# Placement of the Vector engine's wait on the GpSimd convolution fills in the attention and projection block

A Trainium2 kernel in raw Bass, reviewed for correctness before it was run.

## The reference

~~~python
import math, functools
import jax, jax.numpy as jnp
from jax import lax
import numpy as np
D_MODEL = 1024
BATCH = 1
SEQ = 512
DEPTH = 1
DEC_BATCH = 8
DEC_SEQ = 4
PAST_LEN = 1024
PAGE_SIZE = 128
EPS = 1e-6
SSD_HEAD_DIM = 64
SSD_INNER = D_MODEL
SSD_HEADS = SSD_INNER // SSD_HEAD_DIM
SSD_GROUPS = 4
SSD_HPG = SSD_HEADS // SSD_GROUPS
SSD_STATE = 128
SSD_CONV = 4
SSD_CHUNK = 128
SSD_CONV_DIM = SSD_INNER + 2 * SSD_GROUPS * SSD_STATE
ATT_HEADS = 8
ATT_HEAD_DIM = 128
ATT_KV_HEADS = 2
ATT_GROUP = ATT_HEADS // ATT_KV_HEADS
IDX_HEADS = 8
IDX_DIM = 64
TOPK_MAX = 256
Q_BLOCK = 128
N_BUCKETS = 32
MAX_DISTANCE = 128
SC_WIDTH = D_MODEL
SC_KERNEL = 3
N_EXPERT_GROUPS = 4
EXPERTS_PER_GROUP = 8
N_EXPERTS = N_EXPERT_GROUPS * EXPERTS_PER_GROUP
EXPERT_FF = 256
TOP_K_EXPERTS = 2
IN_SIZES = (SSD_INNER, SSD_CONV_DIM, SSD_HEADS,
            ATT_HEADS * ATT_HEAD_DIM, ATT_KV_HEADS * ATT_HEAD_DIM, ATT_KV_HEADS * ATT_HEAD_DIM,
            IDX_HEADS * IDX_DIM, IDX_DIM, IDX_HEADS,
            SC_WIDTH, SC_WIDTH, SC_WIDTH,
            3 * D_MODEL)
N_IN = sum(IN_SIZES)
kernel_name = "hybrid_ssd_dsa_shortconv_hmoe_step"
F32 = jnp.float32
def rms_norm(x, w):
    xf = x.astype(F32)
    y = xf * lax.rsqrt(jnp.mean(xf * xf, axis=-1, keepdims=True) + EPS)
    return (y * w.astype(F32)).astype(x.dtype)
def ada_modulation(c, w, b):
    m = jax.nn.silu(c) @ w + b
    return jnp.split(m[:, None, :], 6, axis=-1)
def causal_dwconv(u, prev, w):
    k = w.shape[0]
    n = u.shape[1]
    full = jnp.concatenate([prev.astype(u.dtype), u], axis=1)
    out = sum(full[:, i:i + n] * w[i] for i in range(k))
    return out, full[:, full.shape[1] - (k - 1):]
def t5_bucket(dist):
    n = jnp.maximum(dist, 0)
    max_exact = N_BUCKETS // 2
    large = max_exact + (jnp.log(jnp.maximum(n, 1).astype(F32) / max_exact)
                         / math.log(MAX_DISTANCE / max_exact) * (N_BUCKETS - max_exact)).astype(jnp.int32)
    large = jnp.minimum(large, N_BUCKETS - 1)
    return jnp.where(n < max_exact, n, large)
def ssd_scan(x, dt, a, bm, cm, h0, chunk):
    b, l, g, j, p = x.shape
    n = bm.shape[-1]
    c = l // chunk
    dt = dt.astype(F32)
    adt = (dt * a).reshape(b, c, chunk, g, j)
    xdt = (x.astype(F32) * dt[..., None]).reshape(b, c, chunk, g, j, p)
    bm = bm.astype(F32).reshape(b, c, chunk, g, n)
    cm = cm.astype(F32).reshape(b, c, chunk, g, n)
    cs = jnp.cumsum(adt, axis=2)
    causal = jnp.tril(jnp.ones((chunk, chunk), dtype=bool))
    seg = cs[:, :, :, None] - cs[:, :, None, :]
    decay_ls = jnp.exp(jnp.where(causal[None, None, :, :, None, None], seg, -jnp.inf))
    cb = jnp.einsum('bclgn,bcsgn->bclsg', cm, bm)
    y_diag = jnp.einsum('bclsgj,bcsgjp->bclgjp', cb[..., None] * decay_ls, xdt)
    decay_to_end = jnp.exp(cs[:, :, -1:] - cs)
    chunk_states = jnp.einsum('bcsgn,bcsgj,bcsgjp->bcgjpn', bm, decay_to_end, xdt)
    chunk_decay = jnp.exp(cs[:, :, -1])
    def step(h, inp):
        st, dec = inp
        return h * dec[..., None, None] + st, h
    h_final, h_in = lax.scan(step, h0.astype(F32),
                             (jnp.moveaxis(chunk_states, 1, 0), jnp.moveaxis(chunk_decay, 1, 0)))
    h_in = jnp.moveaxis(h_in, 0, 1)
    y_off = jnp.einsum('bclgn,bcgjpn,bclgj->bclgjp', cm, h_in, jnp.exp(cs))
    return (y_diag + y_off).reshape(b, l, g, j, p), h_final
def ssd_mixer(z, xbc, dt_raw, conv_prev, h0, conv_w, conv_b, dt_bias, a_log, d_skip, norm_w):
    b, l, _ = z.shape
    xbc, conv_new = causal_dwconv(xbc, conv_prev, conv_w)
    xbc = jax.nn.silu(xbc + conv_b)
    xs, bm, cm = jnp.split(xbc, [SSD_INNER, SSD_INNER + SSD_GROUPS * SSD_STATE], axis=-1)
    dt = jax.nn.softplus(dt_raw.astype(F32) + dt_bias.astype(F32))
    a = -jnp.exp(a_log.astype(F32))
    chunk = SSD_CHUNK if l % SSD_CHUNK == 0 else l
    xs5 = xs.reshape(b, l, SSD_GROUPS, SSD_HPG, SSD_HEAD_DIM)
    y, h_final = ssd_scan(xs5, dt.reshape(b, l, SSD_GROUPS, SSD_HPG), a.reshape(SSD_GROUPS, SSD_HPG),
                          bm.reshape(b, l, SSD_GROUPS, SSD_STATE), cm.reshape(b, l, SSD_GROUPS, SSD_STATE),
                          h0.reshape(b, SSD_GROUPS, SSD_HPG, SSD_HEAD_DIM, SSD_STATE), chunk)
    y = y + d_skip.astype(F32).reshape(SSD_GROUPS, SSD_HPG, 1) * xs5.astype(F32)
    gy = (y.reshape(b, l, SSD_INNER) * jax.nn.silu(z.astype(F32))).reshape(b, l, SSD_GROUPS, -1)
    gy = gy * lax.rsqrt(jnp.mean(gy * gy, axis=-1, keepdims=True) + EPS)
    out = (gy.reshape(b, l, SSD_INNER) * norm_w.astype(F32)).astype(z.dtype)
    return out, conv_new, h_final.reshape(b, SSD_HEADS, SSD_HEAD_DIM, SSD_STATE).astype(z.dtype)
def indexer_topk(qi, wi, ki, q_pos, k_pos, topk):
    s = jax.nn.relu(jnp.einsum('bqhd,bld->bqlh', qi, ki).astype(F32) * IDX_DIM ** -0.5)
    score = jnp.einsum('bqlh,bqh->bql', s, wi.astype(F32)) * IDX_HEADS ** -0.5
    score = jnp.where(k_pos[None, None, :] <= q_pos[None, :, None], score, -jnp.inf)
    _, idx = lax.top_k(score, topk)
    return idx
def attend_selected(q, k_sel, v_sel, key_pos, q_pos, rel_bias):
    b, nq = q.shape[:2]
    nsel = k_sel.shape[2]
    qg = q.reshape(b, nq, ATT_KV_HEADS, ATT_GROUP, ATT_HEAD_DIM)
    logits = jnp.einsum('bqhgd,bqnhd->bqhgn', qg, k_sel).astype(F32) * ATT_HEAD_DIM ** -0.5
    dist = q_pos[None, :, None] - key_pos
    bias = rel_bias[t5_bucket(dist)].astype(F32)
    bias = bias.reshape(b, nq, nsel, ATT_KV_HEADS, ATT_GROUP).transpose(0, 1, 3, 4, 2)
    valid = (dist >= 0)[:, :, None, None, :]
    p = jax.nn.softmax(jnp.where(valid, logits + bias, -jnp.inf), axis=-1).astype(v_sel.dtype)
    out = jnp.einsum('bqhgn,bqnhd->bqhgd', p, v_sel)
    return out.reshape(b, nq, ATT_HEADS * ATT_HEAD_DIM)
def dsa_prompt(q, k, v, qi, ki, wi, rel_bias):
    b, s = q.shape[:2]
    topk = min(TOPK_MAX, s // 4)
    nb = s // Q_BLOCK
    k_pos = jnp.arange(s, dtype=jnp.int32)
    take = jax.vmap(lambda arr, ix: arr[ix])
    def blk(args):
        i, qb, qib, wib = args
        q_pos = i * Q_BLOCK + jnp.arange(Q_BLOCK, dtype=jnp.int32)
        idx = indexer_topk(qib, wib, ki, q_pos, k_pos, topk)
        return attend_selected(qb, take(k, idx), take(v, idx), idx, q_pos, rel_bias)
    to_blocks = lambda a: a.reshape(b, nb, Q_BLOCK, *a.shape[2:]).swapaxes(0, 1)
    out = lax.map(blk, (jnp.arange(nb, dtype=jnp.int32), to_blocks(q), to_blocks(qi), to_blocks(wi)))
    return out.swapaxes(0, 1).reshape(b, s, ATT_HEADS * ATT_HEAD_DIM)
def dsa_sample(q, k, v, qi, ki, wi, cache_k, cache_v, cache_kidx, page_table, rel_bias):
    b, n_new = q.shape[:2]
    past = page_table.shape[1] * PAGE_SIZE
    total = past + n_new
    topk = min(TOPK_MAX, total // 4)
    q_pos = past + jnp.arange(n_new, dtype=jnp.int32)
    k_pos = jnp.arange(total, dtype=jnp.int32)
    ki_past = cache_kidx[page_table].reshape(b, past, IDX_DIM).astype(ki.dtype)
    idx = indexer_topk(qi, wi, jnp.concatenate([ki_past, ki], axis=1), q_pos, k_pos, topk)
    in_past = (idx < past)[..., None, None]
    pidx = jnp.minimum(idx, past - 1)
    phys = jax.vmap(lambda pt, ix: pt[ix])(page_table, pidx // PAGE_SIZE)
    off = pidx % PAGE_SIZE
    nidx = jnp.clip(idx - past, 0, n_new - 1)
    take = jax.vmap(lambda arr, ix: arr[ix])
    k_sel = jnp.where(in_past, cache_k[phys, off].astype(k.dtype), take(k, nidx))
    v_sel = jnp.where(in_past, cache_v[phys, off].astype(v.dtype), take(v, nidx))
    return attend_selected(q, k_sel, v_sel, idx, q_pos, rel_bias)
def hier_moe(h, wg, we, w_gate, w_up, w_down):
    b, l, _ = h.shape
    pg = jax.nn.softmax((h @ wg).astype(F32), axis=-1)
    g_sel = jnp.argmax(pg, axis=-1)
    pg_sel = jnp.max(pg, axis=-1)
    fine = (h @ we).astype(F32).reshape(b, l, N_EXPERT_GROUPS, EXPERTS_PER_GROUP)
    gidx = jnp.broadcast_to(g_sel[..., None, None], (b, l, 1, EXPERTS_PER_GROUP))
    pf = jax.nn.softmax(jnp.take_along_axis(fine, gidx, axis=2)[:, :, 0], axis=-1)
    top_p, top_i = lax.top_k(pf, TOP_K_EXPERTS)
    wts = pg_sel[..., None] * top_p / jnp.sum(top_p, axis=-1, keepdims=True)
    expert_id = g_sel[..., None] * EXPERTS_PER_GROUP + top_i
    combine = jnp.sum(jax.nn.one_hot(expert_id, N_EXPERTS, dtype=F32) * wts[..., None], axis=-2).astype(h.dtype)
    gate = jnp.einsum('bld,edf->blef', h, w_gate)
    up = jnp.einsum('bld,edf->blef', h, w_up)
    act = jax.nn.silu(gate) * up * combine[..., None]
    return jnp.einsum('blef,efd->bld', act, w_down)
def parallel_mixer(h, lw, attend, ssm_conv_prev, ssm_h0, sc_conv_prev):
    b, l, _ = h.shape
    split_at = np.cumsum(IN_SIZES)[:-1].tolist()
    (z, xbc, dt_raw, q, k, v, qi, ki, wi, gb, gc, hv, gate_logits) = jnp.split(h @ lw['w_in'], split_at, axis=-1)
    y_a, ssm_conv_new, ssm_h = ssd_mixer(z, xbc, dt_raw, ssm_conv_prev, ssm_h0, lw['ssm_conv_w'], lw['ssm_conv_b'],
                                         lw['ssm_dt_bias'], lw['ssm_a_log'], lw['ssm_d'], lw['ssm_norm_w'])
    k = k.reshape(b, l, ATT_KV_HEADS, ATT_HEAD_DIM)
    v = v.reshape(b, l, ATT_KV_HEADS, ATT_HEAD_DIM)
    y_b = attend(q.reshape(b, l, ATT_HEADS, ATT_HEAD_DIM), k, v, qi.reshape(b, l, IDX_HEADS, IDX_DIM), ki, wi)
    u, sc_conv_new = causal_dwconv(gc * hv, sc_conv_prev, lw['sc_conv_w'])
    y_c = gb * u
    g_a, g_b, g_c = jnp.split(jax.nn.sigmoid(gate_logits), 3, axis=-1)
    merged = g_a * (y_a @ lw['w_out_ssm']) + g_b * (y_b @ lw['w_out_att']) + g_c * (y_c @ lw['w_out_sc'])
    return merged @ lw['w_o'], (k, v, ki, ssm_h, ssm_conv_new, sc_conv_new)
def layer_forward(x, c, lw, attend, ssm_conv_prev, ssm_h0, sc_conv_prev):
    shift1, scale1, gate1, shift2, scale2, gate2 = ada_modulation(c, lw['ada_w'], lw['ada_b'])
    h = rms_norm(x, lw['norm1_w']) * (1 + scale1) + shift1
    mix, new_state = parallel_mixer(h, lw, attend, ssm_conv_prev, ssm_h0, sc_conv_prev)
    x = x + gate1 * mix
    h = rms_norm(x, lw['norm2_w']) * (1 + scale2) + shift2
    x = x + gate2 * hier_moe(h, lw['router_group_w'], lw['router_expert_w'], lw['exp_w_gate'], lw['exp_w_up'], lw['exp_w_down'])
    return x, new_state
def setup_inputs(seed: int = 0) -> dict:
    key = jax.random.key(seed)
    ks = iter(jax.random.split(key, 40))
    nrm = lambda shape, scale: jax.random.normal(next(ks), shape, F32) * scale
    n_pages = PAST_LEN // PAGE_SIZE
    n_pool = (DEC_BATCH * n_pages * 5) // 4
    page_table = jax.random.permutation(next(ks), n_pool)[:DEC_BATCH * n_pages].reshape(DEC_BATCH, n_pages).astype(jnp.int32)
    dt0 = jnp.exp(jax.random.uniform(next(ks), (DEPTH, SSD_HEADS)) * (math.log(0.1) - math.log(1e-3)) + math.log(1e-3))
    return {
        'x_prompt': nrm((BATCH, SEQ, D_MODEL), 1.0),
        'x_sample': nrm((DEC_BATCH, DEC_SEQ, D_MODEL), 1.0),
        'c_prompt': nrm((BATCH, D_MODEL), 1.0),
        'c_sample': nrm((DEC_BATCH, D_MODEL), 1.0),
        'cache_k': nrm((DEPTH, n_pool, PAGE_SIZE, ATT_KV_HEADS, ATT_HEAD_DIM), 1.0),
        'cache_v': nrm((DEPTH, n_pool, PAGE_SIZE, ATT_KV_HEADS, ATT_HEAD_DIM), 1.0),
        'cache_kidx': nrm((DEPTH, n_pool, PAGE_SIZE, IDX_DIM), 1.0),
        'state_ssm': nrm((DEPTH, DEC_BATCH, SSD_HEADS, SSD_HEAD_DIM, SSD_STATE), 0.3),
        'state_ssm_conv': nrm((DEPTH, DEC_BATCH, SSD_CONV - 1, SSD_CONV_DIM), 1.0),
        'state_sc_conv': nrm((DEPTH, DEC_BATCH, SC_KERNEL - 1, SC_WIDTH), 1.0),
        'page_table': page_table,
        'ada_w': nrm((DEPTH, D_MODEL, 6 * D_MODEL), 0.5 * D_MODEL ** -0.5),
        'ada_b': nrm((DEPTH, 6 * D_MODEL), 0.01),
        'norm1_w': 1.0 + nrm((DEPTH, D_MODEL), 0.01),
        'norm2_w': 1.0 + nrm((DEPTH, D_MODEL), 0.01),
        'w_in': nrm((DEPTH, D_MODEL, N_IN), D_MODEL ** -0.5),
        'ssm_conv_w': nrm((DEPTH, SSD_CONV, SSD_CONV_DIM), SSD_CONV ** -0.5),
        'ssm_conv_b': nrm((DEPTH, SSD_CONV_DIM), 0.01),
        'ssm_dt_bias': dt0 + jnp.log(-jnp.expm1(-dt0)),
        'ssm_a_log': jnp.log(jax.random.uniform(next(ks), (DEPTH, SSD_HEADS), minval=1.0, maxval=16.0)),
        'ssm_d': 1.0 + nrm((DEPTH, SSD_HEADS), 0.1),
        'ssm_norm_w': 1.0 + nrm((DEPTH, SSD_INNER), 0.01),
        'sc_conv_w': nrm((DEPTH, SC_KERNEL, SC_WIDTH), SC_KERNEL ** -0.5),
        'rel_bias': nrm((N_BUCKETS, ATT_HEADS), 0.5),
        'w_out_ssm': nrm((DEPTH, SSD_INNER, D_MODEL), SSD_INNER ** -0.5),
        'w_out_att': nrm((DEPTH, ATT_HEADS * ATT_HEAD_DIM, D_MODEL), (ATT_HEADS * ATT_HEAD_DIM) ** -0.5),
        'w_out_sc': nrm((DEPTH, SC_WIDTH, D_MODEL), SC_WIDTH ** -0.5),
        'w_o': nrm((DEPTH, D_MODEL, D_MODEL), D_MODEL ** -0.5),
        'router_group_w': nrm((DEPTH, D_MODEL, N_EXPERT_GROUPS), D_MODEL ** -0.5),
        'router_expert_w': nrm((DEPTH, D_MODEL, N_EXPERTS), D_MODEL ** -0.5),
        'exp_w_gate': nrm((DEPTH, N_EXPERTS, D_MODEL, EXPERT_FF), D_MODEL ** -0.5),
        'exp_w_up': nrm((DEPTH, N_EXPERTS, D_MODEL, EXPERT_FF), D_MODEL ** -0.5),
        'exp_w_down': nrm((DEPTH, N_EXPERTS, EXPERT_FF, D_MODEL), EXPERT_FF ** -0.5),
        'final_norm_w': 1.0 + nrm((D_MODEL,), 0.01),
    }
def reference(x_prompt, x_sample, c_prompt, c_sample, cache_k, cache_v, cache_kidx, state_ssm, state_ssm_conv,
              state_sc_conv, page_table, ada_w, ada_b, norm1_w, norm2_w, w_in, ssm_conv_w, ssm_conv_b, ssm_dt_bias,
              ssm_a_log, ssm_d, ssm_norm_w, sc_conv_w, rel_bias, w_out_ssm, w_out_att, w_out_sc, w_o,
              router_group_w, router_expert_w, exp_w_gate, exp_w_up, exp_w_down, final_norm_w):
    xp, xs = x_prompt, x_sample
    bp = xp.shape[0]
    prompt_rows = [[] for _ in range(6)]
    sample_rows = [[] for _ in range(6)]
    prompt_attn = functools.partial(dsa_prompt, rel_bias=rel_bias)
    for l in range(DEPTH):
        lw = {'ada_w': ada_w[l], 'ada_b': ada_b[l], 'norm1_w': norm1_w[l], 'norm2_w': norm2_w[l], 'w_in': w_in[l],
              'ssm_conv_w': ssm_conv_w[l], 'ssm_conv_b': ssm_conv_b[l], 'ssm_dt_bias': ssm_dt_bias[l],
              'ssm_a_log': ssm_a_log[l], 'ssm_d': ssm_d[l], 'ssm_norm_w': ssm_norm_w[l], 'sc_conv_w': sc_conv_w[l],
              'w_out_ssm': w_out_ssm[l], 'w_out_att': w_out_att[l], 'w_out_sc': w_out_sc[l], 'w_o': w_o[l],
              'router_group_w': router_group_w[l], 'router_expert_w': router_expert_w[l],
              'exp_w_gate': exp_w_gate[l], 'exp_w_up': exp_w_up[l], 'exp_w_down': exp_w_down[l]}
        xp, st_p = layer_forward(
            xp, c_prompt, lw, prompt_attn,
            jnp.zeros((bp, SSD_CONV - 1, SSD_CONV_DIM), xp.dtype),
            jnp.zeros((bp, SSD_HEADS, SSD_HEAD_DIM, SSD_STATE), xp.dtype),
            jnp.zeros((bp, SC_KERNEL - 1, SC_WIDTH), xp.dtype))
        sample_attn = functools.partial(dsa_sample, cache_k=cache_k[l], cache_v=cache_v[l], cache_kidx=cache_kidx[l],
                                        page_table=page_table, rel_bias=rel_bias)
        xs, st_s = layer_forward(xs, c_sample, lw, sample_attn, state_ssm_conv[l], state_ssm[l], state_sc_conv[l])
        for i in range(6):
            prompt_rows[i].append(st_p[i])
            sample_rows[i].append(st_s[i])
    y_prompt = rms_norm(xp, final_norm_w)
    y_sample = rms_norm(xs, final_norm_w)
    k_p, v_p, kidx_p, ssm_p, ssm_conv_p, sc_conv_p = [jnp.stack(r) for r in prompt_rows]
    k_s, v_s, kidx_s, ssm_s, ssm_conv_s, sc_conv_s = [jnp.stack(r) for r in sample_rows]
    return (y_prompt, y_sample, k_p, v_p, kidx_p, ssm_p, ssm_conv_p, sc_conv_p,
            k_s, v_s, kidx_s, ssm_s, ssm_conv_s, sc_conv_s)
_drawn_inputs = setup_inputs
def setup_inputs(seed=0):
    import zlib
    import numpy as np
    out = dict(_drawn_inputs(seed))
    spreads = {}
    factors = {'cache_k': 8.15,
     'cache_kidx': 3.376,
     'norm1_w': 4.181,
     'norm2_w': 7.771,
     'ssm_conv_b': 11.56,
     'ssm_d': 5.34,
     'ssm_norm_w': 21.919,
     'rel_bias': 3.667,
     'final_norm_w': 175.109}
    for name, (base, spread) in spreads.items():
        noise = np.random.default_rng([zlib.crc32(name.encode()), seed]).standard_normal(out[name].shape)
        drawn = base * np.exp(spread * noise) if base else spread * noise
        out[name] = __import__('jax').numpy.asarray(drawn.astype(out[name].dtype))
    for name, factor in factors.items():
        out[name] = (out[name] * factor).astype(out[name].dtype)
    return out
~~~

## The kernel before

This version failed with a data race:

~~~text
RaceCondition: Single-core race (core 0)
READ(arena) without proper synchronization with prior op WRITE(arena) which is Pool instruction #101, but this READ is only synchronized with Pool instructions through #68.
Prior Instruction I-1529 :  PL Memset out=[dt.float32@arena_set+49152:[[53120, 128], [1, 2]]] mode=Const constant=0 
Current Instruction I-3985 : DVE TensorScalarPtr out=[dt.float32@arena_set+50276:[[53120, 128], [1, 560]]] in=[dt.float32@arena_set+49152:[[53120, 128], [1, 560]], dt.float32@arena_set+1918:[[53120, 128], [1, 1]]] op0=AluOpType.mult reverse0=False op1=AluOpType.bypass reverse1=False apply_transpose=False is_tensor_scalar_addr=False is_scalar_tensor_tensor=False is_tensor_tensor_scan=False negate_second_output=False  update:S[dve_link3]++1
~~~

Parts that the change does not touch are left out, as marked.

~~~python
from contextlib import ExitStack
import numpy as np
import concourse.bass as bass
from concourse import mybir
F32 = mybir.dt.float32
I32 = mybir.dt.int32
U32 = mybir.dt.uint32
ACT = mybir.ActivationFunctionType
ALU = mybir.AluOpType
AX = mybir.AxisListType.X
P = 128
D = 1024
DC = D // P
SEQ = 512
QT = SEQ // P
NB, NS = 8, 4
NEW = NB * NS
NT = SEQ + NEW
HALF = NT // 2
NSEQ = 1 + NB
PAGE = 128
PAGES = 8
PAST = PAGE * PAGES
POOL = 80
KEYS = PAST + NEW
H_ATT, DH, KV = 8, 128, 2
GRP = H_ATT // KV
H_IDX, D_IDX = 8, 64
TOPK_P, TOPK_S = min(256, SEQ // 4), min(256, (PAST + NS) // 4)
H_SSD, P_SSD, N_SSD, G_SSD = 16, 64, 128, 4
HPG = H_SSD // G_SSD
XBC = 16
K_SSD, K_SC = 4, 3
SEG_P, SEG_S = K_SSD - 1 + SEQ, K_SSD - 1 + NS
W_XB = SEG_P + NB * SEG_S
SSEG_P, SSEG_S = K_SC - 1 + SEQ, K_SC - 1 + NS
W_SC = SSEG_P + NB * SSEG_S
NE, FF = 32, 256
NG, EPG = 4, 8
NP = NE // 2
CAP = 64
ROUNDS = -(-(SEQ + NB * NS) // CAP)
HALF_TABLE = ROUNDS * CAP * NP
EPS = 1e-6
NEG_ADD = -1e30
NOT_KEY = -1e38
CHOSEN = -3e38
REL = 384
REL_TOP = 255
RING = 8
T_ADA = 0
T_KI = 16
T_QI = T_KI + 1
T_SMALL = T_QI + 4
T_K = T_SMALL + 1
T_V = T_K + 2
T_Q = T_V + 2
T_Z = T_Q + 8
T_SHORT = T_Z + 48 + 32
T_MERGE = T_SHORT + 16
T_O = T_MERGE + 32
T_END = T_O + 8
# ... lines 63 to 66 left out
O_Z, O_XBC, O_DT, O_Q, O_K, O_V, O_QI, O_KI, O_WI, O_GB, O_GC, O_HV, O_GATE = (
# ... lines 68 to 107 left out
CONST_AT = {}
# ... lines 109 to 112 left out
CONST_W = _at
PARAM_AT = {}
# ... lines 115 to 121 left out
PARAM_W = _at
# ... lines 123 to 141 left out
def build(nc, ins, outs):
    ctx = ExitStack()
    with ctx:
        in_use = []
        def sem(name):
            in_use.append(nc.alloc_semaphore(name=name))
# ... lines 148 to 153 left out
        A = Arena(ctx.enter_context(nc.sbuf_tensor("arena", [P, size], F32)), size)
# ... lines 155 to 193 left out
        psum = ctx.enter_context(nc.psum_tensor("psum", [P, 8, 512], F32))
# ... lines 195 to 197 left out
        rel_dram = nc.dram_tensor("rel_dram", [H_ATT, P, REL + 1], F32).ap()
        short_dram = nc.dram_tensor("short_dram", [8, P, NT], F32).ap()
# ... lines 200 to 268 left out
        page_tab = ctx.enter_context(nc.sbuf_tensor("page_tab", [1, NB * PAGES], I32))
# ... lines 270 to 274 left out
        IDX_UNITS = [(qt, h) for qt in range(1, QT) for h in range(H_IDX)]
        S_UNITS = [(kc, a) for kc in range(3) for a in range(2)]
        KC = [(0, 512), (512, 512), (1024, NEW)]
        with nc.Block() as block:
# ... lines 279 to 533 left out
            def _(dve):
# ... lines 535 to 563 left out
                for kc in range(3):
# ... lines 565 to 568 left out
                        dve.tensor_copy(score_s[:, at:at + w], src).then_inc(s_scopy, 1)
                    else:
                        dve.tensor_tensor(score_s[:, at:at + w], src, const("new_keys", NEW),
                                          ALU.add).then_inc(s_scopy, 1)
        s_ev3, s_fill, s_conv, s_silu, s_state, s_cgst, s_scd, s_top = (sem(n) for n in (
            "tile_out3", "conv_fill", "conv_ready", "silu_done", "conv_state_saved", "sc_state_saved",
            "sc_done", "top_step"))
        v_link3 = sem("dve_link3")
        yc = A.at(a_x, 8, NT)
        tsc = A.at(a_tmp, 2, 3, NT)
        cg = A.at(a_tmp + 3264, 2, W_SC)
        u_sc = A.at(a_tmp + 3264 + 2 * W_SC, W_SC - 2)
        a_ca = a_tmp + 3264 + 3 * W_SC
        cacc = A.at(a_ca, 2, W_XB - 3)
        conv_state = A.at(a_ca + 2 * (W_XB - 3), XBC, 27)
        sc_state = A.at(a_ca + 2 * (W_XB - 3) + XBC * 27, 8, 18)
        LX = W_XB - 3
        LS = W_SC - 2
        def seq_new(row, start, seg, lo, hi):
            return row[:, start:start + NB * seg].rearrange("p (b s) -> p b s", s=seg)[:, :, lo:hi]
        (s_qk, s_lg, s_max, s_exp, s_prob, s_pt4, s_ptout, s_pv, s_o) = (sem(n) for n in (
            "qk_ready", "logits_read", "max_ready", "exp_ready", "probs_ready", "probs_turned", "turned_out",
            "pv_ready", "att_out"))
        sp4 = A.at(a_q + 10 * NT, 3, 512)
        pt4 = A.at(a_q + 10 * NT + 1536, 512)
        a_st = a_q + 10 * NT + 2048
        nmax, esum = A.at(a_st, 32), A.at(a_st + 32, 32)
        s_mrow, s_mturn, s_modout = (sem(n) for n in (
            "modulation_rows", "modulation_turned", "modulation_out"))
        mrow = A.at(a_ca + 2 * (W_XB - 3) + XBC * 27 + 144, 512)
        A_UNITS = [(qt, h) for qt in range(QT) for h in range(H_ATT)]
        NU = len(A_UNITS)
        N_MAIN = 48
        with nc.Block() as block:
            @block.sync
            def _(sp):
                load_tiles(sp, T_Z + RING, T_SHORT + RING)
                sp.wait_ge(s_state, XBC)
                write(sp, outs["conv"], conv_state)
                sp.wait_ge(s_cgst, 8)
                write(sp, outs["sc_conv"], sc_state)
            @block.gpsimd
            def _(pool):
                for m in range(XBC):
                    pool.memset(xb[:, m, 0:3], 0.0)
                    last = pool.tensor_copy(
                        seq_new(xb[:, m, :], SEG_P, SEG_S, 0, 3),
                        param("conv_prev").rearrange("p (m b k) -> p m b k", b=NB, k=3)[:, m])
                last.then_inc(s_fill, 1)
                for i in range(2):
                    last = pool.memset(cg[:, i, 0:2], 0.0)
                last.then_inc(s_fill, 1)
                for m in range(XBC):
                    pool.wait_ge(s_ev3, 8 + m + 1)
                    pool.tensor_copy(conv_state[:, m, 0:3], xb[:, m, SEQ:SEQ + 3])
                    pool.tensor_copy(conv_state[:, m, 3:27].rearrange("p (b k) -> p b k", k=3),
                                     seq_new(xb[:, m, :], SEG_P, SEG_S, 4, 7)).then_inc(s_state, 1)
            @block.tensor
            def _(pe):
                def qk(k):
                    qt, h = A_UNITS[k]
                    if k >= 1:
                        pe.wait_ge(s_lg, k)
                    pe.matmul(psum[:, 4, 0:(qt + 1) * P], lhsT=qT[:, h, qt * P:qt * P + P],
                              rhs=kT[:, h // GRP, 0:(qt + 1) * P], start=True, stop=True).then_inc(s_qk, 1)
                def turn(k):
                    qt, h = A_UNITS[k]
                    pe.wait_ge(s_prob, k + 1)
                    if k >= 1:
                        pe.wait_ge(s_ptout, k)
                    for j in range(qt + 1):
                        mm = pe.transpose(psum[:, 5, j * P:j * P + P], sp4[:, k % 3, j * P:j * P + P],
                                          const("ident"))
                    mm.then_inc(s_pt4, 1)
                def pv(k):
                    qt, h = A_UNITS[k]
                    kv = h // GRP
                    pe.wait_ge(s_ptout, k + 1)
                    if k >= 1:
                        pe.wait_ge(s_o, k)
                    for j in range(qt + 1):
                        mm = pe.matmul(psum[:, 6, 0:P], lhsT=v_tok[:, j, kv * DH:kv * DH + DH],
                                       rhs=pt4[:, j * P:j * P + P], start=(j == 0), stop=(j == qt))
                    mm.then_inc(s_pv, 1)
                def modulation(g):
                    first = ada_tile(g)
                    for j in range(4):
                        tile_ready(pe, first + j)
                    if g:
                        pe.wait_ge(s_modout, g)
                    modulation_half(pe, first, 7, 0)
                    mm = modulation_half(pe, first, 7, 1)
                    mm.then_inc(w_used, 4)
                def modulation_turn(g):
                    pe.wait_ge(s_mrow, g + 1)
                    for q in range(4):
                        mm = pe.matmul(psum[:, 7, q * NSEQ:(q + 1) * NSEQ], lhsT=mrow[:, q * P:q * P + P],
                                       rhs=const("stack")[:, 0:NSEQ], start=True, stop=True)
                    mm.then_inc(s_mturn, 1)
                for u in range(N_MAIN):
                    if 3 <= u < NU + 3:
                        pv(u - 3)
                    if 2 <= u < NU + 2:
                        turn(u - 2)
                    if u < NU:
                        qk(u)
                    if u % 6 == 2 and u > 6:
                        modulation_turn(u // 6 - 1)
                    tile_ready(pe, main_tile(u))
                    if u >= 2:
                        pe.wait_ge(s_ev3, u - 1)
                    project(pe, main_tile(u), pair[u % 2], hT).then_inc(w_used, 1)
                    if u % 6 == 5:
                        modulation(u // 6)
                modulation_turn(7)
            @block.scalar
            def _(act):
                rest = SEQ - HALF
                def tile_out(u):
                    src = pair[u % 2]
                    act.wait_ge(w_used, main_tile(u) + 1)
                    if u < 8:
                        act.activation(halves(zT[:, u, :]), src, ACT.Copy).then_inc(s_ev3, 1)
                    elif u < 24:
                        m = u - 8
                        act.activation(xb[:, m, 3:3 + HALF], src[:, 0, :], ACT.Copy)
                        act.activation(xb[:, m, 3 + HALF:3 + SEQ], src[:, 1, 0:rest], ACT.Copy)
                        act.activation(seq_new(xb[:, m, :], SEG_P, SEG_S, 3, 7),
                                       src[:, 1, rest:HALF].rearrange("p (b t) -> p b t", t=NS),
                                       ACT.Copy).then_inc(s_ev3, 1)
                    else:
                        m, i = (u - 24) // 3, (u - 24) % 3
                        if m >= 2:
                            act.wait_ge(s_scd, m - 1)
                        act.activation(halves(tsc[:, m % 2, i, :]), src, ACT.Copy).then_inc(s_ev3, 1)
                def silu(j):
                    act.wait_ge(s_conv, j + 1)
                    act.wait_ge(s_state, j + 1)
                    act.activation(xb[:, j, 0:LX], cacc[:, j % 2, :], ACT.Silu).then_inc(s_silu, 1)
                for u in range(N_MAIN + 1):
                    if u:
                        tile_out(u - 1)
                    if 3 <= u < NU + 3:
                        qt, h = A_UNITS[u - 3]
                        act.wait_ge(s_pv, u - 2)
                        act.activation(qT[:, h, qt * P:qt * P + P], psum[:, 6, 0:P], ACT.Copy).then_inc(s_o, 1)
                    if 2 <= u < NU + 2:
                        w = (A_UNITS[u - 2][0] + 1) * P
                        act.wait_ge(s_pt4, u - 1)
                        if u >= 3:
                            act.wait_ge(s_pv, u - 2)
                        act.activation(pt4[:, 0:w], psum[:, 5, 0:w], ACT.Copy).then_inc(s_ptout, 1)
                    if u % 6 == 0 and u:
                        g = u // 6 - 1
                        act.wait_ge(w_used, ada_tile(g) + 4)
                        if g:
                            act.wait_ge(s_mturn, g)
                        act.activation(mrow, psum[:, 7, :], ACT.Copy).then_inc(s_mrow, 1)
                    if u < NU:
                        w = (A_UNITS[u][0] + 1) * P
                        act.wait_ge(s_max, u + 1)
                        act.activation(sp4[:, u % 3, 0:w], sp4[:, u % 3, 0:w], ACT.Exp, bias=nmax[:, u:u + 1],
                                       accum_out=esum[:, u:u + 1]).then_inc(s_exp, 1)
                    if u > NU:
                        silu(u - NU - 1)
            @block.vector
            def _(dve):
                link = Link(dve, v_link3)
                def attend(k):
                    qt, h = A_UNITS[k]
                    w = (qt + 1) * P
                    s = sp4[:, k % 3, 0:w]
                    mask = score_p[qt] if qt else const("future_add")
                    dve.wait_ge(s_qk, k + 1)
                    if k >= 3:
                        dve.wait_ge(s_pt4, k - 2)
                    dve.scalar_tensor_tensor(s, psum[:, 4, 0:w], DH ** -0.5, mask, ALU.mult,
                                             ALU.add).then_inc(s_lg, 1)
                    dve.wait_ge(s_lg, k + 1)
                    last, nb = (s[:, w - 256:w], near[:, h, :]) if qt else (s, near[:, h, P:2 * P])
                    link(dve.tensor_tensor(last, last, nb, ALU.add))
                    dve.tensor_reduce(nmax[:, k:k + 1], s, AX, ALU.max, negate=True).then_inc(s_max, 1)
                def normalise(k):
                    w = (A_UNITS[k][0] + 1) * P
                    s = sp4[:, k % 3, 0:w]
                    dve.wait_ge(s_exp, k + 1)
                    link(dve.reciprocal(esum[:, k:k + 1], esum[:, k:k + 1]))
                    dve.tensor_scalar(s, s, esum[:, k:k + 1], None, ALU.mult).then_inc(s_prob, 1)
                steps = [0]
                def top_round(rows):
                    for i, s in rows:
                        dve.max(best8[0:s.shape[0], i, :], s).then_inc(s_top, 1)
                    for n, (i, s) in enumerate(rows):
                        dve.wait_ge(s_top, steps[0] + n + 1)
                        dve.match_replace(s, best8[0:s.shape[0], i, :], s, CHOSEN).then_inc(s_top, 1)
                    steps[0] += 2 * len(rows)
                    dve.wait_ge(s_top, steps[0])
                def mask_of(s):
                    link(dve.tensor_scalar(s, s, CHOSEN * 0.7, NEG_ADD, ALU.is_gt, ALU.mult))
                def conv(m):
                    if m == 0:
                        dve.wait_ge(s_fill, 2)
                    dve.wait_ge(s_ev3, 8 + m + 1)
                    if m >= 2:
                        dve.wait_ge(s_silu, m - 1)
                    w = param("conv_w").rearrange("p (m k) -> p m k", k=K_SSD)[:, m, :]
                    acc = cacc[:, m % 2, :]
                    link(dve.tensor_scalar(acc, xb[:, m, 0:LX], w[:, 0:1], param("conv_b")[:, m:m + 1],
                                           ALU.mult, ALU.add))
                    for k in range(1, K_SSD):
                        last = dve.scalar_tensor_tensor(acc, xb[:, m, k:k + LX], w[:, k:k + 1], acc,
                                                        ALU.mult, ALU.add)
                        if k < K_SSD - 1:
                            link(last)
                    last.then_inc(s_conv, 1)
                def short(m):
                    row = cg[:, m % 2, :]
                    c_, h_, b_ = (tsc[:, m % 2, i, :] for i in range(3))
                    by_seq = lambda a: a[:, SEQ:NT].rearrange("p (b t) -> p b t", t=NS)
                    dve.wait_ge(s_ev3, 24 + 3 * m + 3)
                    dve.tensor_tensor(row[:, 2:2 + SEQ], c_[:, 0:SEQ], h_[:, 0:SEQ], ALU.mult)
                    dve.tensor_copy(seq_new(row, SSEG_P, SSEG_S, 0, 2),
                                    param("sc_prev").rearrange("p (m b k) -> p m b k", b=NB, k=2)[:, m])
                    link(dve.tensor_tensor(seq_new(row, SSEG_P, SSEG_S, 2, 6), by_seq(c_), by_seq(h_),
                                           ALU.mult))
                    dve.tensor_copy(sc_state[:, m, 0:2], row[:, SEQ:SEQ + 2])
                    dve.tensor_copy(sc_state[:, m, 2:18].rearrange("p (b k) -> p b k", k=2),
                                    seq_new(row, SSEG_P, SSEG_S, 4, 6)).then_inc(s_cgst, 1)
                    w = param("sc_w").rearrange("p (m k) -> p m k", k=K_SC)[:, m, :]
                    link(dve.tensor_scalar(u_sc, row[:, 0:LS], w[:, 0:1], None, ALU.mult))
                    for k in range(1, K_SC):
                        link(dve.scalar_tensor_tensor(u_sc, row[:, k:k + LS], w[:, k:k + 1], u_sc,
                                                      ALU.mult, ALU.add))
                    dve.tensor_tensor(yc[:, m, 0:SEQ], u_sc[:, 0:SEQ], b_[:, 0:SEQ], ALU.mult)
                    for b in range(NB):
                        at = SSEG_P + b * SSEG_S
                        last = dve.tensor_tensor(yc[:, m, SEQ + b * NS:SEQ + b * NS + NS],
                                                 u_sc[:, at:at + NS],
                                                 b_[:, SEQ + b * NS:SEQ + b * NS + NS], ALU.mult)
                    link(last)
                    dve.sem_inc(s_scd, 1)
                def modulation_out(g):
                    dve.wait_ge(s_mturn, g + 1)
                    at = T_KI + 4 * g
                    dve.tensor_tensor(
                        mods[:, at:at + 4, :], psum[:, 7, 0:4 * NSEQ].rearrange("p (m n) -> p m n", n=NSEQ),
                        param("ada_b")[:, at:at + 4].unsqueeze(2).to_broadcast([P, 4, NSEQ]),
                        ALU.add).then_inc(s_modout, 1)
                prompt_rows = [(i, score_p[i + 1]) for i in range(3)]
                for u in range(N_MAIN + 2):
                    if 1 <= u <= NU:
                        normalise(u - 1)
                    if u == 0:
                        dve.wait_ge(s_near, 16)
                    if u < NU:
                        attend(u)
                    if u < 8:
                        for _ in range(TOPK_P // 64):
                            top_round(prompt_rows)
                        if u == 7:
                            for _, s in prompt_rows:
                                mask_of(s)
                    elif u < NU:
                        for _ in range((u - 7) * 4 // 3 - (u - 8) * 4 // 3):
                            top_round([(3, score_s)])
                    if u % 6 == 3 and 6 < u < N_MAIN:
                        modulation_out(u // 6 - 1)
                    if u == NU:
                        mask_of(score_s)
                    if NU <= u < NU + XBC:
                        conv(u - NU)
                    if u >= 28 and (u - 28) % 3 == 0 and u <= 49:
                        short((u - 28) // 3)
                modulation_out(7)
                dve.wait_ge(s_modout, 8)
                gain_of(dve, link, 1, "norm2")
        s_kvused, s_qz, s_sl5, s_smax, s_sexp, s_sprob, s_st, s_stout, s_so, s_qz0, s_nearl = (sem(n) for n in (
            "pages_used", "q_spread", "slogits_read", "smax_ready", "sexp_ready", "sprobs_ready",
            "sprobs_turned", "sturned_out", "satt_out", "q_zeroed", "snear_loaded"))
        s_kvs = [sem(f"pages_loaded{i}") for i in range(2)]
        v_link5 = sem("dve_link5")
        pages = A.at(a_tmp, 2, PAGES * 256)
        ss5 = A.at(a_tmp + 4096, KEYS)
        pts = A.at(a_tmp + 4096 + KEYS, PAGES, P)
        ptn = A.at(a_tmp + 4096 + KEYS + 1024, P, parts=NEW)
        snear = A.at(a_tmp + 4096 + KEYS + 1152, P + NS)
        st5 = A.at(a_tmp + 4096 + KEYS + 1152 + P + NS, 4)
        o5 = A.at(a_tmp + 4096 + KEYS + 1152 + P + NS + 4, 2 * P)
        s_o5, s_ot = sem("satt_rows_out"), sem("satt_turned")
        qz = A.at(a_sc, KV, NB, 32)
        s_shps, s_shsig, s_short = sem("short_in_psum"), sem("short_gate"), sem("short_gated")
        s_shout = [sem(f"short_written{i}") for i in range(2)]
        sg5 = A.at(a_q + 10 * NT, 2, HALF)
        short5 = A.at(a_q + 11 * NT, 2, NT)
        def pages_in(eng, k):
            for u in range(0, 16, 4):
                src = ins["pages_k" if u % 8 < 4 else "pages_v"]
                with eng.Fori(0, 2) as q:
                    of_seq = [eng.value_load(page_tab[0:1, bass.ds(q * 4 + ((4 * (u // 8) + j // 2) * PAGES
                                                                            + 2 * k + j % 2), 1)],
                                             min_val=0, max_val=POOL - 1) for j in range(PAGES)]
                    eng.wait_ge(s_kvused, q * 2 + (u + k + 1))
                    for j in range(PAGES):
                        eng.dma_start(pages[:, k, j * 256:j * 256 + 256],
                                      src[bass.ds(of_seq[j], 1)].rearrange("a p n -> (a p) n")).then_inc(s_kvs[k], 16)
        with nc.Block() as block:
            @block.sync
            def _(sp):
                for g in range(4):
                    sp.dma_start(snear[32 * g:32 * g + 32, :], slid(0, NS, 0, P + NS)).then_inc(s_nearl, 16)
                pages_in(sp, 0)
            @block.gpsimd
            def _(pool):
                pool.memset(qz, 0.0).then_inc(s_qz0, 1)
                pages_in(pool, 1)
            @block.tensor
            def _(pe):
                pe.sem_inc(s_kvused, 2)
                pe.wait_ge(s_qz, NB)
                def short_half(j):
                    m, h = j // 2, j % 2
                    if j:
                        pe.wait_ge(s_short, j)
                    for k, (bank, act_of) in enumerate(((5, yc), (7, hT))):
                        n = T_SHORT + 2 * m + k
                        tile_ready(pe, n)
                        for c in range(DC):
                            mm = pe.matmul(psum[:, bank, 0:HALF], lhsT=w_of(n, c),
                                           rhs=act_of[:, c, h * HALF:(h + 1) * HALF],
                                           start=(c == 0), stop=(c == DC - 1))
                        mm.then_inc(w_used if h else s_shps, 1)
                for a in range(2):
                    if a:
                        pe.wait_ge(s_sl5, 1)
                    for kc in range(3):
                        at, w = KC[kc]
                        pe.matmul(psum[:, kc, 0:w],
                                  lhsT=const("token_row", NEW).rearrange("p (a n) -> p a n", a=2)[:, a, :],
                                  rhs=score_s[:, at:at + w], start=True, stop=False)
                    for kv in range(KV):
                        pe.matmul(psum[:, 2, 0:NEW],
                                  lhsT=qz[:, kv, 4 * a:4 * a + 4, :].rearrange("p b n -> p (b n)"),
                                  rhs=kT[:, kv, SEQ:NT], start=False, stop=(kv == 1))
                    for jp in range(4):
                        u = 8 * a + jp
                        short_half(u)
                        pe.wait_ge(s_kvs[u % 2], 16 * PAGES * (u // 2 + 1))
                        page = pages[:, u % 2, :].rearrange("p (b j v n) -> p b j v n", b=4, v=KV, n=PAGE)
                        for kv in range(KV):
                            for b4 in range(4):
                                out = psum[32 * b4:32 * b4 + 32, jp // 2, jp % 2 * 256:jp % 2 * 256 + 256]
                                mm = pe.matmul(out.rearrange("p (j n) -> p j n", n=PAGE),
                                               lhsT=qz[:, kv, 4 * a + b4, :], rhs=page[:, b4, :, kv, :],
                                               start=False, stop=(kv == 1 and jp % 2 == 1))
                        mm.then_inc(s_kvused, 1)
                    short_half(8 * a + 4)
                    pe.wait_ge(s_sprob, a + 1)
                    if a:
                        pe.wait_ge(s_so, 1)
                    for j in range(PAGES):
                        pe.transpose(psum[:, 3 + j // 4, (j % 4) * P:(j % 4) * P + P],
                                     ss5[:, j * P:j * P + P], const("ident"))
                    pe.transpose(psum[0:NEW, 6, 2 * P:3 * P], ss5[:, PAST:KEYS], const("ident")).then_inc(s_st, 1)
                    short_half(8 * a + 5)
                    pe.wait_ge(s_stout, a + 1)
                    pe.matmul(psum[:, 6, 0:256], lhsT=ptn, rhs=v_tok[0:NEW, 4, :], start=True, stop=False)
                    for jp in range(4):
                        u = 8 * a + 4 + jp
                        if jp == 2:
                            short_half(8 * a + 6)
                        pe.wait_ge(s_kvs[u % 2], 16 * PAGES * (u // 2 + 1))
                        for j in range(2):
                            for b4 in range(4):
                                at = (2 * b4 + j) * 256
                                mm = pe.matmul(psum[32 * b4:32 * b4 + 32, 6, 0:256],
                                               lhsT=pts[:, 2 * jp + j, 32 * b4:32 * b4 + 32],
                                               rhs=pages[:, u % 2, at:at + 256], start=False,
                                               stop=(jp == 3 and j == 1))
                        mm.then_inc(s_kvused, 1)
                    short_half(8 * a + 7)
                    pe.wait_ge(s_o5, a + 1)
                    for kv in range(KV):
                        mm = pe.transpose(psum[:, 6, 256 + kv * P:256 + kv * P + P], o5[:, kv * DH:kv * DH + DH],
                                          const("ident"))
                    mm.then_inc(s_ot, 1)
            @block.scalar
            def _(act):
                act.wait_ge(s_qz0, 1)
                for b in range(NB):
                    for kv in range(KV):
                        last = act.activation(
                            qz[:, kv, b, 16 * kv:16 * kv + 16].rearrange("p (g t) -> p g t", t=NS),
                            qT[:, GRP * kv:GRP * kv + GRP, SEQ + NS * b:SEQ + NS * b + NS], ACT.Copy,
                            scale=DH ** -0.5)
                    last.then_inc(s_qz, 1)
                def sigmoid(j):
                    m = j // 2
                    if j % 2:
                        act.wait_ge(w_used, T_SHORT + j + 1)
                    else:
                        act.wait_ge(s_shps, j + 2)
                    if j >= 2:
                        act.wait_ge(s_short, j - 1)
                    act.activation(sg5[:, j % 2, :], psum[:, 7, 0:HALF], ACT.Sigmoid).then_inc(s_shsig, 1)
                    if j % 2:
                        load_tile(act, T_SHORT + RING + j - 1)
                        load_tile(act, T_SHORT + RING + j)
                    elif j:
                        write_short(m - 1)
                def write_short(m):
                    act.wait_ge(s_short, 2 * m + 2)
                    act.dma_start(short_dram[m], short5[:, m % 2, :]).then_inc(s_shout[m % 2], 16)
                for a in range(2):
                    for j in range(8 * a, 8 * a + 4):
                        sigmoid(j)
                    act.wait_ge(s_smax, a + 1)
                    act.activation(ss5, ss5, ACT.Exp, bias=st5[:, 2 * a:2 * a + 1],
                                   accum_out=st5[:, 2 * a + 1:2 * a + 2]).then_inc(s_sexp, 1)
                    sigmoid(8 * a + 4)
                    act.wait_ge(s_st, a + 1)
                    act.activation(pts[:, 0:4, :], psum[:, 3, :].rearrange("p (j n) -> p j n", n=P), ACT.Copy)
                    act.activation(pts[:, 4:8, :], psum[:, 4, :].rearrange("p (j n) -> p j n", n=P), ACT.Copy)
                    act.activation(ptn, psum[0:NEW, 6, 2 * P:3 * P], ACT.Copy).then_inc(s_stout, 1)
                    for j in range(8 * a + 5, 8 * a + 7):
                        sigmoid(j)
                    act.wait_ge(s_kvused, 2 + 8 * a + 8)
                    act.activation(o5, psum[:, 6, 0:256], ACT.Copy).then_inc(s_o5, 1)
                    sigmoid(8 * a + 7)
                    act.wait_ge(s_ot, a + 1)
                    for b4 in range(4):
                        at = SEQ + NS * (4 * a + b4)
                        for kv in range(KV):
                            row = 256 + kv * P + 32 * b4 + 16 * kv
                            last = act.activation(
                                qT[:, GRP * kv:GRP * kv + GRP, at:at + NS],
                                psum[:, 6, row:row + 16].rearrange("p (g t) -> p g t", t=NS), ACT.Copy)
                    last.then_inc(s_so, 1)
                write_short(7)
                for k in range(2):
                    act.wait_ge(s_shout[k], 16 * 4)
            @block.vector
            def _(dve):
                link = Link(dve, v_link5)
                dve.wait_ge(s_nearl, 16 * 4)
                def gated(j):
                    m, h = j // 2, j % 2
                    dve.wait_ge(s_shsig, j + 1)
                    if h == 0 and m >= 2:
                        dve.wait_ge(s_shout[m % 2], 16 * (m // 2))
                    dve.tensor_tensor(short5[:, m % 2, h * HALF:(h + 1) * HALF], sg5[:, h, :],
# ... lines 1019 to 1048 left out
        EARLY = 4
# ... lines 1050 to 1068 left out
        C_UNITS = [(i, g) for i in range(QT) for g in range(G_SSD)]
        NCU = len(C_UNITS)
# ... lines 1071 to 1396 left out
        LATE = 8 - EARLY
        N_UNITS = LATE + 8
# ... lines 1399 to 1532 left out
        NR = 5
# ... lines 1534 to 1558 left out
        NO_ROW = 4 * NT
        table = nc.dram_tensor("slot_table", [2 * HALF_TABLE, 1], I32).ap()
        h2_rows = nc.dram_tensor("h2_rows", [NT, D], F32).ap()
        y_rows = nc.dram_tensor("y_rows", [2 * NT, D], F32).ap()
# ... lines 1563 to 2053 left out
OUTS = {"y": (P, DC, NT), "k": (P, 2, NT), "v": (P, 5, 256), "ki": (D_IDX, NT), "ssm_p": (N_SSD, D),
        "conv": (P, XBC, 27), "sc_conv": (P, 8, 18), "ssm_s": (N_SSD, NB * D)}
def launch(nc, arrays):
    ins = {k: nc.dram_tensor(f"in_{k}", a.shape, mybir.dt.from_np(a.dtype), kind="ExternalInput").ap()
           for k, a in arrays.items()}
    outs = {k: nc.dram_tensor(f"out_{k}", s, F32, kind="ExternalOutput").ap() for k, s in OUTS.items()}
# ... lines 2060 to 2084 left out
~~~

## The change

In the fused attention and projection block, GpSimd zeroes the causal padding of both convolution inputs, `xb` and `cg`, and copies in the saved SSD convolution history. Vector must see these fills before it runs either `conv` or `short`. The change takes the wait on `s_fill` out of `conv(0)` and places it once ahead of the unit loop, so that one wait covers both consumers whichever runs first.

~~~diff
--- before.py
+++ after.py
@@ -765,10 +765,8 @@
                     dve.wait_ge(s_top, steps[0])
                 def mask_of(s):
                     link(dve.tensor_scalar(s, s, CHOSEN * 0.7, NEG_ADD, ALU.is_gt, ALU.mult))
                 def conv(m):
-                    if m == 0:
-                        dve.wait_ge(s_fill, 2)
                     dve.wait_ge(s_ev3, 8 + m + 1)
                     if m >= 2:
                         dve.wait_ge(s_silu, m - 1)
                     w = param("conv_w").rearrange("p (m k) -> p m k", k=K_SSD)[:, m, :]
@@ -814,8 +812,9 @@
                         mods[:, at:at + 4, :], psum[:, 7, 0:4 * NSEQ].rearrange("p (m n) -> p m n", n=NSEQ),
                         param("ada_b")[:, at:at + 4].unsqueeze(2).to_broadcast([P, 4, NSEQ]),
                         ALU.add).then_inc(s_modout, 1)
                 prompt_rows = [(i, score_p[i + 1]) for i in range(3)]
+                dve.wait_ge(s_fill, 2)
                 for u in range(N_MAIN + 2):
                     if 1 <= u <= NU:
                         normalise(u - 1)
                     if u == 0:
~~~

## The check

The check is the build for the chip, then a run in the instruction-level simulator with its race detector on. The run must end, and the outputs must be finite and agree with the reference within bounds. The ways it can end:

A. it passes
B. a data race: two accesses to the same memory (SBUF, PSUM or DRAM) that nothing orders, a PSUM bank conflict among them
C. a semaphore race: a wait that different increments can meet, or an increment or clear that is not ordered with a wait and can change what the wait sees
D. deadlock or hang: instructions wait on each other for ever, whether the build finds the cycle, the simulator stops, or the run times out
E. NaN or inf turns up in an output or on the way
F. wrong values: finite, but they differ from the reference by more than the check allows
G. a read of memory that was never written or still holds another tile's data, or an access out of bounds
H. the build refuses the kernel: no space, an operand or instruction that the hardware rules do not allow, or a check of the builder such as low-precision accumulation
I. the chip stops the program with an error

## The review, before the run

**The reported race.** The DVE loop runs `short` when `u >= 28 and (u - 28) % 3 == 0`, and `conv(u - NU)` from `NU` = 32.
- `short(0)` therefore reads `row[:, 0:LS]` four units before `conv(0)`, which held the only wait on `s_fill`.
- The addresses agree. `cg` starts at 49152, and `u_sc` at 49152 + 2·562 = 50276, with 560 columns.
- Pool was known only through #68. Sixteen memset and copy pairs make #69 to #100, so the two `cg` memsets are #101 and #102.

**The new wait.**
- `s_fill` gets one increment from the last `xb` copy (#100) and one from the second `cg` memset (#102). No other increment is visible.
- Reaching 2 means #102 has completed. The detector's "through #68" wording counts Pool progress in order, so #101 is covered too.
- The wait precedes `short(0)` at u=28, `short(1)` at u=31 and all of `conv`.
- One wait suffices. DVE writes `row[:, 2:514]` and the sample segments from column 514, so columns 0:2 stay zero for m=2..7.

**Deadlock from waiting earlier.** Pool runs all its fills before its first `pool.wait_ge(s_ev3, ...)`, so it needs nothing from DVE to reach 2. PE and ACT can stall at `s_lg` and `s_max` only until those small fills finish.

**Remaining order in the loop.**
- `short(m)` at u=28+3m wants `s_ev3` ≥ 27+3m. ACT supplies that at its iteration 27+3m. The last, m=7, falls at u=49, inside `range(50)`.
- ACT refills `tsc` for m≥2 after `s_scd` ≥ m-1. `link(last)` comes before `sem_inc(s_scd, 1)`, so the DVE reads are complete.
- `conv(m)` at u=32+m needs `silu(m-2)`, which ACT runs at u=31+m. `silu(j)` at 33+j needs `conv(j)` at 32+j. There is no cycle.
- `silu` overwrites `xb` after both `s_conv` and `s_state`. The first orders it behind the DVE reads, the second behind Pool's fill and state copy.
- `modulation_turn` covers g=0..6 at u=8..44 plus a final 7. `modulation_out` covers g=0..6 at u=9..45 plus 7. ACT copies `mrow` eight times. Bank 7 is reused for the next group only after `s_modout`.
- Banks 4, 5 and 6 are returned through `s_lg`, `s_ptout` and `s_o`. The three `sp4` slots wait on `s_pt4` ≥ k-2.
- Top-k rounds: 2·8·8 = 128 for the prompt and 32·8 = 256 for the samples.

**Space and shapes.** `mrow` ends at 53062 of 53120 columns. `u_sc` ends at 50836, before `a_ca` at 50838. Sample output b=7 reads `u_sc` columns 556:560 of 560.

**The next block.** Unit n of `pages_in` waits for `s_kvused` ≥ n+1, which with the initial 2 means unit n-2 is finished. Each `s_shout` semaphore gets four writes, matching the final 64.

**Least trusted place.** `short(0)` and `short(1)` write `yc` at `a_x` while attention units 29 to 31 still run. If `near` or the prompt scores shared the columns that these two write, values could be wrong. `score_s` cannot overlap `yc` safely, since the next block uses both. `qz` reuses `a_sc`, which suggests that the prompt scores are there. The full layout is in lines not shown.

The earlier run stopped at u=28, so later `short` and `conv` trips and later blocks were not exercised by that run. A second unordered access there is the main remaining risk. The visible waits show none, and the edit does not change arithmetic, layout or PSUM use.

Chances: A 0.76, B 0.10, C 0.02, D 0.03, E 0.02, F 0.04, G 0.02, H 0.01, I 0.00.

Forecast: A

## The result

The version failed with a data race.

~~~text
RaceCondition: Single-core race (core 0)
WRITE(arena) without proper synchronization with prior op READ(arena) that updates out_written to 80, but this WRITE only waited on out_written >= 64. Both are SDMA packets (numbered per (queue, engine) ring, over the whole run, in the order their producers registered them): prior is packets on HWDGE queue of SP (qSPDynamicHW) engines 0,1,2,3,4,5,6,7,8,9,10,11,12,13,14,15 (#130 on engine 0); current is packets on HWDGE queue of SP (qSPDynamicHW) engines 0,1,2,3,4,5,6,7 (#134 on engine 0): the two DMAs spray these bytes over their engines differently (or the simulator does not know which engine [cut]
Prior Instruction I-1492 :  SP DMACopy wait:S[conv_state_saved]>=16 out=[dt.float32@out_conv_set:[[432, 128], [1, 432]]] in=[dt.float32@arena_set+51974:[[53120, 128], [1, 432]]] queue=qSPDynamicHW mode=Copy oob_is_err=True cce_op=AluOpType.bypass single_packet=False ant_dge_precooked=True  update:S[out_written]+=16
Current Instruction I-4402 :  SP DMACopy out=[dt.float32@arena_set+3451872:[[53120, 32], [1, 1], [1, 132]]] in=[dt.float32@rel_dram_set+127:[[49280, 8], [384, 4], [1, 132]]] queue=qSPDynamicHW mode=Copy oob_is_err=True cce_op=AluOpType.bypass single_packet=False ant_dge_precooked=False  update:S[snear_loaded]+=16
~~~

## The repair

A later version passed the same check. Against the failing version:

~~~diff
--- before.py
+++ after.py
@@ -575,42 +575,43 @@
             "sc_done", "top_step"))
         v_link3 = sem("dve_link3")
         yc = A.at(a_x, 8, NT)
         tsc = A.at(a_tmp, 2, 3, NT)
         cg = A.at(a_tmp + 3264, 2, W_SC)
         u_sc = A.at(a_tmp + 3264 + 2 * W_SC, W_SC - 2)
         a_ca = a_tmp + 3264 + 3 * W_SC
         cacc = A.at(a_ca, 2, W_XB - 3)
         conv_state = A.at(a_ca + 2 * (W_XB - 3), XBC, 27)
-        sc_state = A.at(a_ca + 2 * (W_XB - 3) + XBC * 27, 8, 18)
+        sc_state = A.at(a_ca + 2 * (W_XB - 3) + XBC * 27 + 512, 8, 18)
         LX = W_XB - 3
         LS = W_SC - 2
         def seq_new(row, start, seg, lo, hi):
             return row[:, start:start + NB * seg].rearrange("p (b s) -> p b s", s=seg)[:, :, lo:hi]
         (s_qk, s_lg, s_max, s_exp, s_prob, s_pt4, s_ptout, s_pv, s_o) = (sem(n) for n in (
             "qk_ready", "logits_read", "max_ready", "exp_ready", "probs_ready", "probs_turned", "turned_out",
             "pv_ready", "att_out"))
         sp4 = A.at(a_q + 10 * NT, 3, 512)
         pt4 = A.at(a_q + 10 * NT + 1536, 512)
         a_st = a_q + 10 * NT + 2048
         nmax, esum = A.at(a_st, 32), A.at(a_st + 32, 32)
         s_mrow, s_mturn, s_modout = (sem(n) for n in (
             "modulation_rows", "modulation_turned", "modulation_out"))
-        mrow = A.at(a_ca + 2 * (W_XB - 3) + XBC * 27 + 144, 512)
+        mrow = A.at(a_ca + 2 * (W_XB - 3) + XBC * 27, 512)
         A_UNITS = [(qt, h) for qt in range(QT) for h in range(H_ATT)]
         NU = len(A_UNITS)
         N_MAIN = 48
         with nc.Block() as block:
             @block.sync
             def _(sp):
-                load_tiles(sp, T_Z + RING, T_SHORT + RING)
+                load_tiles(sp, T_Z + RING, T_Z + RING + 48)
                 sp.wait_ge(s_state, XBC)
                 write(sp, outs["conv"], conv_state)
+                load_tiles(sp, T_Z + RING + 48, T_SHORT + RING)
                 sp.wait_ge(s_cgst, 8)
                 write(sp, outs["sc_conv"], sc_state)
             @block.gpsimd
             def _(pool):
                 for m in range(XBC):
                     pool.memset(xb[:, m, 0:3], 0.0)
                     last = pool.tensor_copy(
                         seq_new(xb[:, m, :], SEG_P, SEG_S, 0, 3),
                         param("conv_prev").rearrange("p (m b k) -> p m b k", b=NB, k=3)[:, m])
@@ -867,21 +868,23 @@
                                                                             + 2 * k + j % 2), 1)],
                                              min_val=0, max_val=POOL - 1) for j in range(PAGES)]
                     eng.wait_ge(s_kvused, q * 2 + (u + k + 1))
                     for j in range(PAGES):
                         eng.dma_start(pages[:, k, j * 256:j * 256 + 256],
                                       src[bass.ds(of_seq[j], 1)].rearrange("a p n -> (a p) n")).then_inc(s_kvs[k], 16)
         with nc.Block() as block:
             @block.sync
             def _(sp):
+                sp.wait_ge(s_out, outs_written[0] - 16)
                 for g in range(4):
                     sp.dma_start(snear[32 * g:32 * g + 32, :], slid(0, NS, 0, P + NS)).then_inc(s_nearl, 16)
                 pages_in(sp, 0)
+                sp.wait_ge(s_out, outs_written[0])
             @block.gpsimd
             def _(pool):
                 pool.memset(qz, 0.0).then_inc(s_qz0, 1)
                 pages_in(pool, 1)
             @block.tensor
             def _(pe):
                 pe.sem_inc(s_kvused, 2)
                 pe.wait_ge(s_qz, NB)
                 def short_half(j):
~~~

## Which parts matter

Each of these was run through the same check:

- only the part of the repair at lines 584 to 584 (from `sc_state = A.at(a_ca + 2 * (W_XB - 3) + XBC * 27, 8, 18)`) of the failing version: failed with a data race, as before
- only the part of the repair at lines 598 to 598 (from `mrow = A.at(a_ca + 2 * (W_XB - 3) + XBC * 27 + 144, 512)`) of the failing version: failed with a data race, as before
- only the part of the repair at lines 605 to 608 (from `load_tiles(sp, T_Z + RING, T_SHORT + RING)`) of the failing version: passed the check
- only the part of the repair at lines 876 to 876 (from `for g in range(4):`) of the failing version: failed with a semaphore race ("SemaphoreRace: SP (I-4401) waits for semaphore $129 out_written >= 80, which can be met by SP (I-1492) (incremented it to 80) and also by SP (I-1494) (incremented it to 96): on hardware the wait may pass after either.")
- only the part of the repair at lines 879 to 879 (from `@block.gpsimd`) of the failing version: failed with a data race, as before

## Why

**The change did its job.** The earlier report, Pool #101 against the Vector read of `cg` that fills `u_sc`, is gone. The new report names a different pair of instructions, and the change touched no line that issues either of them.

**The two accesses overlap.** From the earlier report, `cg` lies at 49152, so `a_tmp` = 49152 − 3264 = 45888.
- `conv_state` begins at 50838 + 2·568 = 51974 and holds 432 columns, 51974 to 52405. This is the source of I-1492, `write(sp, outs["conv"], conv_state)`.
- `snear` begins at `a_tmp + 4096 + KEYS + 1152` = 45888 + 4096 + 1056 + 1152 = 52192 and holds 132 columns, 52192 to 52323. They lie inside `conv_state`.
- The current write starts at 3451872 = 64·53120 + 52192, which is partition 64. It is therefore the `g` = 2 trip of `for g in range(4):`.

**Nothing orders them.** SP issues the conv store after all its tile loads, then waits on `s_cgst`, issues the sc_conv store and enters the next block. There the four `snear` loads are its first DMAs and carry no wait. `s_state` says the data is ready to be stored, not that the store has read it. The store's completion takes `out_written` from 64 to 80, and SP is known only to have seen 64. The report itself shows that the block boundary supplied no such wait.

**Why trip 2 is named.** The store uses engines 0 to 15 and the load engines 0 to 7. In a 128-partition split, partitions 64 to 95 belong to engines 8 to 15, so no ring is shared for those bytes. Trips 0 and 1 cover partitions 0 to 63, which map to engines 0 to 7. That the detector accepts them through ring order is an inference.

**What removes it.** The part at lines 605 to 608 passes alone. It issues the conv store after the first 48 of the block's 80 tile loads, so 32 tile loads follow it on the SP queue. PE waits for tiles up to `T_SHORT` − 1 in this block. SP's last load, tile `T_SHORT + RING - 1`, must reuse the slot of tile `T_SHORT` − 1, since `RING` is 8. SP thus learns that a DMA queued behind the store has completed. The body of `load_tiles` is not shown, so this chain is inferred from the tile counts and the passing run. It is real ordering if each tile load uses all 16 engines, because a completion increment lands only after the earlier writes of its SDMA engine. The tile shape is not shown.

**What does not.**
- The wait before the `snear` loop is in the right place, but alone it is a semaphore race. `outs_written[0] - 16` is 80, and both stores add to `out_written`, so 80 can be met by a mixture. In the full repair the store is already ordered earlier, and the wait passes there.
- The wait after `pages_in` comes after the racing write and cannot help.
- Moving `sc_state` or `mrow` leaves `conv_state` and `snear` in place. Either move alone also makes the two overlap each other. Together they lift `sc_state` (52406 to 52549) out of `o5` (52328 to 52583). No run required this.

An explicit alternative is one wait for `out_written` ≥ 96 before the `snear` loop. If no other store adds to `out_written` by then, only both completed stores can satisfy it (not run).

## On a chip

It could do harm. The Trainium skill's page "DMA: Bandwidth & Descriptors" says nothing orders DMAs across the 16 engines and that the completion semaphore is the ordering to use, so the `snear` load could land before the store has read partitions 64 to 127, putting bias values into columns 218 to 349 of the conv output. The `s_cgst` wait and the block change lie between the two, so how often it would strike is not shown.

## The review in hindsight

The review closed the reported race correctly, and the first report did move on.

It missed the fault in two steps. "**Space and shapes.** `mrow` ends at 53062 of 53120 columns" compared buffers only within one block. "**The next block.** Unit n of `pages_in` waits for `s_kvused`" began with the pages and passed over the `snear` loads that precede them. No step of the review checked whether the previous block's output stores were finished by then.

The review already had 49152 for `cg`, which gives `a_tmp` = 45888. Both blocks carve buffers from `a_tmp`, so listing `conv_state` at 51974 and `snear` at 52192 side by side would have shown the overlap. The only visible waits around the two output stores, `s_state` and `s_cgst`, concern their source data and not their completion.

"Least trusted place" pointed to `a_x` and `a_sc`, while the `a_tmp` overlay, printed for both blocks, went unchecked. The sentence "A second unordered access there is the main remaining risk" was right, but it was left as a chance and not traced.

## What to carry to other kernels

When a wait is added for one reported race, walk on past that point: the run ends at the first pair reported, and older faults behind it may not have been reached. Where a later phase reuses an arena region, list the column ranges of both phases and treat every outgoing store as a reader until its own completion, or that of a DMA queued behind it on the same queue that uses all of its engines, has been waited for. If several stores share one semaphore, an intermediate count does not show which one finished, so wait for the full total, wait for each store to complete before issuing the next, or give each store its own semaphore. Issuing them in order on one queue does not settle which count belongs to which.
